# A change to a kernel

A Trainium2 kernel in Tile for eight cores. Each change is traced through the code before it is run; then its result is given, and at the end why.

## The inputs

From the reference program:

~~~python
D_MODEL = 1024
BATCH = 1
SEQ = 256
DEPTH = 2
CHUNK = 64
QBLK = 128
N_ATTN_HEADS = 8
ATTN_HEAD_DIM = 64
N_IDX_HEADS = 8
IDX_HEAD_DIM = 64
TOPK_MAX = 256
N_GLA_HEADS = 4
GLA_HEAD_K = 64
GLA_HEAD_V = 128
GLA_GATE_RANK = 16
GLA_GATE_TAU = 16.0
D_FF = 2816
PLE_DIM = 256
EPS = 1e-6
ATTN_W = N_ATTN_HEADS * ATTN_HEAD_DIM
IDX_Q_W = N_IDX_HEADS * IDX_HEAD_DIM
GLA_K_W = N_GLA_HEADS * GLA_HEAD_K
GLA_V_W = N_GLA_HEADS * GLA_HEAD_V
SPLIT_SIZES = (ATTN_W, ATTN_W, ATTN_W, IDX_Q_W, IDX_HEAD_DIM, N_IDX_HEADS,
               GLA_K_W, GLA_K_W, GLA_V_W, GLA_V_W, GLA_GATE_RANK, D_MODEL, D_MODEL)
W_IN = 5720
kernel_name = "hybrid_dsa_gla_macaron_ple"
_drawn_inputs = setup_float32
def setup_float32(seed: int = 0) -> dict:
    key = jax.random.key(0)
    ks = jax.random.split(key, 24)
    nrm = lambda k, shape, fan: jax.random.normal(k, shape, jnp.float32) * (fan ** -0.5)
    gain = lambda k, shape: 1.0 + 0.01 * jax.random.normal(k, shape, jnp.float32)
    L = DEPTH
    return {
        "x": jax.random.normal(ks[0], (BATCH, SEQ, D_MODEL), jnp.float32),
        "p": jax.random.normal(ks[1], (DEPTH, BATCH, SEQ, PLE_DIM), jnp.float32),
        "w_in": nrm(ks[2], (L, D_MODEL, W_IN), D_MODEL),
        "gla_gate_w2": nrm(ks[3], (L, GLA_GATE_RANK, GLA_K_W), GLA_GATE_RANK),
        "gla_gate_b": 0.1 * jax.random.normal(ks[4], (L, GLA_K_W), jnp.float32),
        "gla_norm": gain(ks[5], (L, GLA_HEAD_V)),
        "w_branch_a": nrm(ks[6], (L, ATTN_W, D_MODEL), ATTN_W),
        "w_branch_b": nrm(ks[7], (L, GLA_V_W, D_MODEL), GLA_V_W),
        "w_out": nrm(ks[8], (L, D_MODEL, D_MODEL), D_MODEL),
        "norm_ff1": gain(ks[9], (L, D_MODEL)),
        "norm_mix": gain(ks[10], (L, D_MODEL)),
        "norm_ff2": gain(ks[11], (L, D_MODEL)),
        "norm_ple": gain(ks[12], (L, D_MODEL)),
        "ff1_w_gate": nrm(ks[13], (L, D_MODEL, D_FF), D_MODEL),
        "ff1_w_up": nrm(ks[14], (L, D_MODEL, D_FF), D_MODEL),
        "ff1_w_down": nrm(ks[15], (L, D_FF, D_MODEL), D_FF),
        "ff2_w_gate": nrm(ks[16], (L, D_MODEL, D_FF), D_MODEL),
        "ff2_w_up": nrm(ks[17], (L, D_MODEL, D_FF), D_MODEL),
        "ff2_w_down": nrm(ks[18], (L, D_FF, D_MODEL), D_FF),
        "ple_w_proj": nrm(ks[19], (L, PLE_DIM, D_MODEL), PLE_DIM),
        "ple_w_gate": nrm(ks[20], (L, D_MODEL, D_MODEL), D_MODEL),
        "norm_final": gain(ks[21], (D_MODEL,)),
    }
def setup_float32(seed=0):
    import zlib
    import numpy as np
    out = dict(_drawn_inputs(seed))
    spreads = {}
    factors = {'gla_gate_b': 3.043,
     'gla_norm': 8.0,
     'norm_ff1': 4.909,
     'norm_mix': 3.511,
     'norm_ff2': 8.0,
     'norm_ple': 8.0,
     'norm_final': 5.49}
    for name, (base, spread) in spreads.items():
        noise = np.random.default_rng([zlib.crc32(name.encode()), seed]).standard_normal(out[name].shape)
        drawn = base * np.exp(spread * noise) if base else spread * noise
        out[name] = __import__('jax').numpy.asarray(drawn.astype(out[name].dtype))
    for name, factor in factors.items():
        out[name] = (out[name] * factor).astype(out[name].dtype)
    return out
def setup_inputs():
    return {k: jnp.asarray(v).astype(jnp.bfloat16) for k, v in setup_float32(0).items()}
~~~

## The kernel

This version passes the check below. Parts that the changes do not touch are left out, as marked.

~~~python
import ml_dtypes
import numpy as np
import concourse.bass as bass
from concourse import mybir
BF = mybir.dt.bfloat16
FP = mybir.dt.float16
F32 = mybir.dt.float32
I32 = mybir.dt.int32
AF = mybir.ActivationFunctionType
OP = mybir.AluOpType
AX = mybir.AxisListType
G = [list(range(8))]
ALL = ("core_a", "core_b", "hbm")
L, S, D, R8, NR = 2, 256, 1024, 8, 32
FT = D // 128
DFF = 352
KT = ((0, 128), (128, 128), (256, 96))
EPS = 1e-6
NEG = -1.0e30
INADM = -2.0e30
O_AQ, O_AK, O_AV, O_IQ, O_IK, O_IW = 0, 512, 1024, 1536, 2048, 2112
O_GQ, O_GK, O_GV, O_GR, O_GA, O_MA, O_MB = 2120, 2376, 2632, 3144, 3656, 3672, 4696
# ... lines 23 to 63 left out
def kernel(tc, ins, outs):
# ... lines 65 to 73 left out
    with tc.sbuf_pool(name="const", bufs=1) as cp, tc.sbuf_pool(name="wts", bufs=2) as wp, \
            tc.sbuf_pool(name="act", bufs=1) as ap, tc.psum_pool(name="ps", bufs=7) as pp, tc.psum_pool(name="wps", bufs=1) as wpp:
        def ps(name):
            return pp.tile([128, 512], F32, name=name, tag="ps")
        def T(shape, dt, name, bufs=None):
            return ap.tile(shape, dt, name=name, tag=name, **({"bufs": bufs} if bufs else {}))
        xrow = cp.tile([32, D], BF, name="xrow")
        nc.sync.dma_start(out=xrow[:], in_=ins["x"][0, :, :])
        idb = cp.tile([128, 128], BF, name="idb")
        nc.scalar.dma_start(out=idb[:], in_=d_idb[:, :])
        NV = 4 * L + 1
        grow1 = cp.tile([L * 8, 128], BF, name="grow1")
# ... lines 86 to 89 left out
        def want(key, shape, bufs, parts):
            def alloc():
                if key not in Wt:
                    Wt[key] = wp.tile(shape, BF, name=key[0] + "_t", tag=key[0] if key[0] not in ("g1", "g2") else "g", bufs=bufs)
                return Wt[key]
            for cost, fn in parts:
                queue.append((cost, key, alloc, fn))
        def pump(anchor, us):
            while queue and us > 0:
                cost, _, alloc, fn = queue.pop(0)
                last[0] = anchor
                us -= cost
                t = alloc()
                for d in fn(t):
                    if anchor is not None:
                        tc.add_manual_dep(d.ins, anchor.ins.name, mybir.DependencyInfo(
                            mybir.DependencyClass.Sync, mybir.DependencyReason.DATA), reason="pace")
        last = [None]
        def W(key):
            while any(q[1] == key for q in queue):
                pump(last[0], 0.01)
            return Wt[key]
        def kp(ap_):
            return ap_.rearrange("(k p) f -> p k f", p=128)
        def ff_gu(l, f):
            def half(nm, off, k0):
                def fn(t):
                    return [nc.sync.dma_start(out=t[:, k0:k0 + 4, off:off + DFF],
                                              in_=kp(ins[f"{f}_w_{nm}"][l, :, :])[:, k0:k0 + 4, :])]
                return fn
            want(("gu", l, f), [128, 8, 2 * DFF], 3,
                 [(1.1, half("gate", 0, 0)), (1.1, half("gate", 0, 4)), (1.1, half("up", DFF, 0)), (1.1, half("up", DFF, 4))])
        def ff_dn(l, f):
            src = ins[f"{f}_w_down"]
            want(("dn", l, f), [128, 3, D], 2, [
                (1.5, lambda t: [nc.sync.dma_start(out=t[:, 0:2, :], in_=src[l, 0:256, :].rearrange("(k p) f -> p k f", p=128))]),
                (0.6, lambda t: [nc.sync.dma_start(out=t[0:96, 2, :], in_=src[l, 256:352, :])])])
        def mix_idx(l):
            w = ins["w_in"]
            want(("wik", l), [128, 8, 136], 2, [(0.8, lambda t: [
                nc.sync.dma_start(out=t[:, :, 64:136], in_=kp(w[l, :, O_IK:O_IK + 72]))])])
            want(("wiq", l), [128, 8, 512], 2, [(3.2, lambda t: [
                nc.sync.dma_start(out=t[:], in_=kp(w[l, :, O_IQ:O_IQ + 512]))])])
        def mix_own(l):
            w = ins["w_in"]
            def cols(off, n, at, mul=None):
                m = n if mul is None else mul
                def fn(t):
                    return [nc.sync.dma_start(out=t[:, :, at:at + n], in_=kp(w[l, :, bass.ds(off, n)]))]
                return fn
# ... lines 140 to 149 left out
        def mix_out(l):
            want(("wbr", l), [128, 8, 128], 2, [(1.5, lambda t: [
                nc.sync.dma_start(out=t[0:64, :, :], in_=ins["w_branch_a"][l, :, :].rearrange("(r p) f -> p r f", p=64)),
                nc.sync.dma_start(out=t[64:128, :, :], in_=ins["w_branch_b"][l, :, :].rearrange("(r p) f -> p r f", p=64))])])
            want(("wo", l), [128, D], 2, [(0.8, lambda t: [nc.sync.dma_start(out=t[:], in_=ins["w_out"][l, :, :])])])
        def ple(l):
            want(("pw", l), [128, 2, D], 1, [(1.5, lambda t: [
                nc.sync.dma_start(out=t[:], in_=kp(ins["ple_w_proj"][l, :, :]))])])
            want(("pg", l), [128, 8, D], 1, [
                (1.5, (lambda k: lambda t: [nc.sync.dma_start(out=t[:, k:k + 2, :], in_=kp(ins["ple_w_gate"][l, :, :])[:, k:k + 2, :])])(k))
                for k in (0, 2, 4, 6)])
# ... lines 161 to 170 left out
        epst = cp.tile([128, 1], F32, name="epst")
        nc.vector.memset(epst[:], EPS)
        one16 = cp.tile([128, 64], FP, name="one16")
        nc.vector.memset(one16[:], 1.0)
        mhalf = cp.tile([128, 2], F32, name="mhalf")
        nc.gpsimd.memset(mhalf[:], -0.5)
        pwarm = wpp.tile([128, 512], F32, name="pwarm")
        onesw = cp.tile([128, 512], BF, name="onesw")
        nc.vector.memset(onesw[:], 1.0 / D)
        onesm = onesw[:, 0:128]
        nrow = cp.tile([32, 128], BF, name="nrow")
        nc.vector.memset(nrow[:], 0.0)
        w2 = cp.tile([33, L, 64], BF, name="w2")
        nc.vector.memset(w2[:], 0.0)
        grow2 = cp.tile([(NV - L) * 8, 128], BF, name="grow2")
# ... lines 186 to 192 left out
        id16 = cp.tile([128, 128], FP, name="id16")
        idf = cp.tile([128, 128], F32, name="idf")
        c16 = cp.tile([128, 2, 512], FP, name="c16")
        c32 = cp.tile([128, 304], F32, name="c32")
        adm = cp.tile([32, 256], BF, name="adm")
        gaT = cp.tile([33, S], FP, name="gaT")
        nc.gpsimd.memset(gaT[:], 0.0)
        nc.gpsimd.memset(gaT[32:33, :], 1.0)
        prow = cp.tile([32, L, 256], BF, name="prow")
        sel16 = cp.tile([128, 32], FP, name="sel16")
        idn = cp.tile([32, 32], BF, name="idn")
        gnT = cp.tile([128, 32], F32, name="gnT")
        pT = cp.tile([128, 2 * L, NR], BF, name="pT")
        causal2, bmask = c32[:, 0:256], c32[:, 288:304]
        def late_loads(anchor):
            pump(anchor, 2.0)
            dep(nc.sync.dma_start(out=id16[:], in_=d_id[:, :]), anchor)
            dep(nc.sync.dma_start(out=c16[:], in_=d16[:, :].rearrange("p (b f) -> p b f", b=2)), anchor)
            dep(nc.sync.dma_start(out=c32[:], in_=d32[:, :]), anchor)
            dep(nc.sync.dma_start(out=adm[:], in_=dadm[bass.ds(pid, 1), :, :].rearrange("o p f -> (o p) f")), anchor)
            dep(nc.sync.dma_start(out=prow[:], in_=ins["p"][:, 0, :, :].rearrange("l r f -> r l f")), anchor)
        def dep(d, anchor):
            tc.add_manual_dep(d.ins, anchor.ins.name, mybir.DependencyInfo(
                mybir.DependencyClass.Sync, mybir.DependencyReason.DATA), reason="pace")
        with tc.manual_schedule(engines={mybir.EngineType.PE, mybir.EngineType.Activation, mybir.EngineType.DVE, mybir.EngineType.Pool}):
            xps = []
            for j in range(2):
                xp = pp.tile([128, 1024], BF, name="xp", tag="ps")
# ... lines 221 to 223 left out
            gp1 = pp.tile([128, 1024], BF, name="gp", tag="ps")
            nc.tensor.transpose(gp1[:, 0:L * 8], grow1[:], idb[0:L * 8, 0:L * 8])
            gains = cp.tile([128, NV, 8], F32, name="gains")
            nc.vector.tensor_copy(gains[:, 0:L].rearrange("p a b -> p (a b)"), gp1[:, 0:L * 8])
            def setup_gains():
                gp2 = pp.tile([128, 1024], BF, name="gp", tag="ps")
                n2 = (NV - L) * 8
                nc.tensor.transpose(gp2[:, 0:n2], grow2[:], idb[0:n2, 0:n2])
                nc.tensor.transpose(gp2[:, 128:160], nrow[:], idb[0:32, 0:32])
                nc.vector.tensor_copy(gains[:, L:].rearrange("p a b -> p (a b)"), gp2[:, 0:n2])
                nc.vector.tensor_scalar(gnT[:], gp2[:, 128:160], 0.5, None, OP.mult)
            def setup_rest():
                ppp = pp.tile([128, 1024], BF, name="ppp", tag="ps")
                for k in range(2 * L):
                    nc.tensor.transpose(ppp[:, k * NR:(k + 1) * NR], prow[:, k // 2, (k % 2) * 128:(k % 2 + 1) * 128], idb[0:32, 0:32])
                nc.vector.tensor_copy(idf[:], id16[:])
                nc.vector.tensor_copy(sel16[:], c32[:, 256:288])
                nc.vector.tensor_scalar(idn[:], idb[0:32, 0:32], NEG, None, OP.mult)
                nc.vector.tensor_copy(pT[:].rearrange("p a b -> p (a b)"), ppp[:, 0:2 * L * NR])
            XT = [128, 4, NR]
            def flat(t):
                return t[:].rearrange("p a b -> p (a b)")
            def warm(n):
                for _ in range(n):
                    nc.tensor.matmul(pwarm[:], onesm, onesw[:], start=True, stop=True)
            cur = {}
            def scales(gi):
                g2 = T([128, FT, NR], F32, "g2")
                nc.gpsimd.tensor_tensor(g2[:], gains[:, gi].unsqueeze(2).to_broadcast([128, FT, NR]),
                                        cur["rs"][:].unsqueeze(1).to_broadcast([128, FT, NR]), OP.mult)
                cur["g2"] = g2
                cur["irs"] = inv_scale(cur["rs"])
            def row_scale(xs):
                ss = ps("ss")
                for j in range(2):
                    sq = T(XT, BF, f"sq{j}")
                    nc.scalar.activation(flat(sq), xs[j], AF.Square)
                    for k in range(4):
                        nc.tensor.matmul(ss[:, 0:NR], onesm, sq[:, k, :], start=(j + k == 0), stop=(j * 4 + k == FT - 1))
                return finish_scale(ss)
            def finish_scale(ss):
                ln = T([128, NR], F32, "ln")
                nc.scalar.activation(ln[:], ss[:, 0:NR], AF.Ln, bias=epst[:, 0:1])
                rs = T([128, NR], F32, "rs", 2)
                nc.scalar.activation(rs[:], ln[:], AF.Exp, scale=-0.5)
                return rs
            def inv_scale(rs):
                irs = T([128, NR], F32, "irs", 2)
                nc.vector.reciprocal(irs[:], rs[:])
                return irs
            def norm(ys, pool_sq=False, scale_first=False, fill=None):
                xg = [T(XT, FP, f"xg{j}") for j in range(2)]
                sq = [T(XT, BF, f"sq{j}") for j in range(2)]
                def gain(j):
                    nc.vector.tensor_tensor(xg[j][:], ys[j].rearrange("p (a b) -> p a b", b=NR), cur["g2"][:, 4 * j:4 * j + 4], OP.mult)
                def square(j):
                    if pool_sq and j == 1:
                        nc.scalar.preload_act_table_set("natural_log_exp_and_others")
                        nc.gpsimd.tensor_tensor(flat(sq[j]), ys[j], ys[j], OP.mult)
                    else:
                        nc.scalar.activation(flat(sq[j]), ys[j], AF.Square)
                for j in range(2):
                    for fn in ((square, gain) if scale_first else (gain, square)):
                        fn(j)
                ss = ps("ss")
                for j in range(2):
                    if fill and j == 0:
                        fill(0, xg)
                    for k in range(4):
                        nc.tensor.matmul(ss[:, 0:NR], onesm, sq[j][:, k, :], start=(j + k == 0), stop=(j * 4 + k == FT - 1))
                    if fill and j == 0:
                        fill(1, xg)
                return xg, finish_scale(ss)
            def factor(rs):
                f = T([128, NR], F32, "f")
                a = nc.vector.tensor_tensor(f[:], rs[:], cur["irs"][:], OP.mult)
                cur["rs"] = rs
                return f, a
            def keep(ys):
                xn = []
                for j in range(2):
                    t = T([128, 128], F32, f"x{j}", 2)
                    nc.vector.tensor_copy(t[:], ys[j])
                    xn.append(t)
                return xn
            class Block:
                def __init__(self, tiles, reduce):
                    self.n = 2 if reduce else 0
                    self.red = [T([128, R8, 128], FP, f"red{j}", 2) for j in range(self.n)]
                    self.dst = [t[:] for t in self.red] + tiles
                    self.cm = tc.collective(replica_groups=G, shared_outs=self.dst, sems=len(self.dst))
                    self.cc = self.cm.__enter__()
                def put(self, i, src, **kw):
                    inc = self.cc.remote_dma_broadcast_einops(self.dst[i], src, remote_sem=self.cc.sems[i], **kw)
                    self.cc.wait_inc(self.cc.sems[i], inc, acquire=[self.dst[i]])
                def send(self, i, src):
                    self.put(self.n + i, src, repeat="R p f -> S p R f")
                def scatter(self, j, src):
                    self.put(j, src, rearrange="R p S f -> S p R f")
                def close(self):
                    self.cm.__exit__(None, None, None)
            def ff_bufs():
                st = {"hT": [T([128, R8, 4, NR], FP, f"hT{j}", 2) for j in range(2)], "fall": T([128, R8, NR], F32, "fall", 2)}
                return st, [t[:].rearrange("p a b c -> p a (b c)") for t in st["hT"]] + [st["fall"][:]]
            def mix_bufs():
                st = {"hT": [T([128, R8, 4, NR], FP, f"hT{j}", 2) for j in range(2)], "ik": T([128, R8, NR], F32, "ik"),
                      "mall": T([32, R8, 256], BF, "mall"), "oall": T([128, R8, S], FP, "oall"), "oaall": T([64, R8, S], FP, "oaall")}
                h = [t[:].rearrange("p a b c -> p a (b c)") for t in st["hT"]]
                return st, [h[0], st["ik"][:], h[1], st["mall"][:], st["oall"][H], st["oaall"][:]]
            def end_bufs():
                t = wp.tile([32, R8, D], BF, name="ofin", tag="pg", bufs=1)
                return {"out": t}, [t[:, :, 512 * j:512 * j + 512] for j in range(2)]
            H = slice(64, 128)
            def advance(bufs):
                cur["blk"].close()
                cur["st"], tiles = bufs()
                cur["blk"] = Block(tiles, True)
            def reduce_rows(emit, xs, us, filler=None):
                blk = cur["blk"]
                dst = blk.red
                srcs = [emit(0), emit(1)]
                for j in range(2):
                    blk.scatter(j, srcs[j][0][:].rearrange("p s a b -> p s (a b)"))
                if us:
                    pump(srcs[1][1], us)
                ys = []
                for j in range(2):
                    y = ps("ysum")
                    nc.tensor.matmul(y[:, 0:128], idf[:], xs[j][:], start=True, stop=False)
                    ys.append(y)
                if filler:
                    filler()
                warm(1 if filler else 4)
                for j in range(2):
                    for r in range(R8):
                        nc.tensor.matmul(ys[j][:, 0:128], id16[:], dst[j][:, r, :], start=False, stop=(r == R8 - 1))
                return [y[:, 0:128] for y in ys]
            def evac(dst, pst, f0, nf, scale, eng):
                o = dst[:, :, f0:f0 + nf, :].rearrange("p s k r -> p k s r")
                i = pst[:, 0:nf * 256].rearrange("p (k s r) -> p k s r", k=nf, s=R8)
                for k in range(nf):
                    if eng == "act":
                        a = nc.scalar.activation(o[:, k], i[:, k], AF.Copy, scale=scale)
                    else:
                        a = nc.vector.tensor_scalar(o[:, k], i[:, k], scale, None, OP.mult)
                return a
            GROUPS = (((0, 2, "act"), (2, 2, "dve")), ((0, 2, "act"), (2, 1, "dve"), (3, 1, "act")))
            def partial(j, mm, scale):
                src = T([128, R8, 4, NR], FP, f"asrc{j}")
                psts = [ps("pd") for _ in GROUPS[j]]
                if j == 0:
                    for b in range(2):
                        mm(psts[b][:, 0:256], 2 * b, (0, 1))
                for b, (f0, nf, eng) in enumerate(GROUPS[j]):
                    for kk in range(nf):
                        mm(psts[b][:, kk * 256:(kk + 1) * 256], 4 * j + f0 + kk, (2,) if j == 0 and kk == 0 else (0, 1, 2))
                    a = evac(src, psts[b], f0, nf, scale, eng)
                return src, a
            def v3(t, n=256):
                return t[:, 0:n].rearrange("p (a b) -> p a b", b=NR)
            def ffn(l, f, ys, us, us2, gnext, bufs, nwarm, first=False, filler=None):
                gu = W(("gu", l, f))
                if first:
# ... lines 387 to 415 left out
                def mms(w_, c, half):
                    c0, cn = KT[c]
                    if (w_, c) not in pt:
                        pt[w_, c] = ps("pgu")
                    for k in range(4 * half, 4 * half + 4):
                        nc.tensor.matmul(v3(pt[w_, c])[0:cn], gu[:, k, w_ * DFF + c0:w_ * DFF + c0 + cn], hT[k // 4][:, :, k % 4, :],
                                         start=(k == 0), stop=(k == FT - 1))
                def gate(c):
                    cn = KT[c][1]
                    sg = T([128, S], F32, f"sg{c}")
                    if first:
                        nc.scalar.activation(sg[0:cn, :], pt[0, c][0:cn, 0:256], AF.Silu)
                        return sg
                    nc.vector.tensor_tensor(sg[0:cn, :], pt[0, c][0:cn, 0:256], fa[0:cn, :], OP.mult)
                    nc.scalar.activation(sg[0:cn, :], sg[0:cn, :], AF.Silu)
                    nc.vector.tensor_tensor(sg[0:cn, :], sg[0:cn, :], fa[0:cn, :], OP.mult)
                    return sg
                def up(c, sg):
                    cn = KT[c][1]
                    nc.vector.scalar_tensor_tensor(aT[0:cn, c, :], pt[1, c][0:cn, 0:256], 1.0 / 16, sg[0:cn, :], OP.mult, OP.mult)
# ... lines 436 to 446 left out
                for c, sgc in ((1, sg1), (2, sg2)):
                    for half in range(2):
                        mms(1, c, half)
                    up(c, sgc)
                nc.scalar.preload_act_table_set("natural_log_exp_and_others")
                dn = W(("dn", l, f))
                if f == "ff1":
                    wik = W(("wik", l))
                    nc.gpsimd.tensor_copy(wik[:, :, 0:64], wik[:, :, 64:128])
                def mm(o, ft, cs):
                    for c in cs:
                        cn = KT[c][1]
                        nc.tensor.matmul(o, dn[0:cn, c, ft * 128:(ft + 1) * 128], aT[0:cn, c, :], start=(c == 0), stop=(c == 2))
                if first:
                    setup_rest()
                return reduce_rows(lambda j: partial(j, mm, 8.0), xs, us2, filler)
            def mixer(l, ys):
                blk, st_ = cur["blk"], cur["st"]
                send = blk.send
                hT, ik, mall, oall, oaall = (st_[n] for n in ("hT", "ik", "mall", "oall", "oaall"))
                wik, wiq = W(("wik", l)), W(("wiq", l))
                pik = ps("pik")
                def fill(j, xg):
                    warm(1)
                    if j == 1:
                        for k in range(4):
                            nc.tensor.matmul(pik[:, 0:NR], wik[:, k, 0:128], xg[0][:, k, :], start=(k == 0), stop=False)
                xg, rs = norm(ys, scale_first=True, fill=fill)
                h = lambda k: xg[k // 4][:, k % 4, :]
                hTk = lambda k: hT[k // 4][:, :, k % 4, :]
                ikl = T([128, NR], F32, "ikl")
                for k in range(4, FT):
                    nc.tensor.matmul(pik[:, 0:NR], wik[:, k, 0:128], h(k), start=False, stop=(k == FT - 1))
                xf = [T(XT, F32, f"xf{j}") for j in range(2)]
                for j in range(2):
                    nc.vector.tensor_tensor(xf[j][:], ys[j].rearrange("p (a b) -> p a b", b=NR), cur["g2"][:, 4 * j:4 * j + 4], OP.mult)
                fr, fop = factor(rs)
                iop = nc.vector.tensor_tensor(ikl[:], pik[:, 0:NR], fr[:], OP.mult)
                hs = [T(XT, FP, f"h{j}") for j in range(2)]
                for j in range(2):
                    nc.vector.tensor_tensor(hs[j][:], xf[j][:], fr[:].unsqueeze(1).to_broadcast(XT), OP.mult)
                send(1, ikl[:])
                send(0, flat(hs[0]))
                send(2, flat(hs[1]))
                scales(2 * L + l)
                pump(iop, 5.4 if l == 0 else 6.0)
                win = W(("win", l))
                xs = keep(ys)
                piw = ps("piw")
                for k in range(FT):
                    for j in range(4):
                        nc.tensor.matmul(piw[32 * j:32 * j + 32, 0:8], h(k), wik[:, k, 128:136], start=(k == 0), stop=(k == FT - 1),
                                         tile_position=(0, 32 * j), skip_group_check=True)
                wsel = T([128, 16], F32, "wsel")
                iwv = T([128, 2], F32, "iwv")
                for j in range(2):
                    nc.vector.scalar_tensor_tensor(wsel[:, 8 * j:8 * j + 8], piw[:, 0:8], 512.0 ** -0.5, bmask[:, 8 * j:8 * j + 8],
                                                   OP.mult, OP.mult, accum_out=iwv[:, j:j + 1])
                wab, wsg = T([128, 1], F32, "wab"), T([128, 1], F32, "wsg")
                selw = T([128, 32], FP, "selw")
                piq = ps("piq")
                for pr in range(4):
                    for k in range(FT):
                        nc.tensor.matmul(piq[:, pr * NR:(pr + 1) * NR], wiq[:, k, pr * 128:(pr + 1) * 128], h(k),
                                         start=(k == 0), stop=(k == FT - 1))
                iq = T([128, 128], F32, "iq")
                nc.scalar.copy(iq[:], piq[:, 0:128])
# ... lines 514 to 519 left out
                def proj(pst, c0, n, ks, m0=0):
                    for k in ks:
                        nc.tensor.matmul(v3(pst)[0:n], win[:, k, c0:c0 + n], hTk(k), start=(k == 0), stop=(k == FT - 1))
                pI = ps("pI")
                def score(lhs, rhs, start, stop):
                    for g in range(2):
                        nc.tensor.matmul(pI[32 * g:32 * g + 32, 0:128], lhs, rhs[:, 128 * g:128 * g + 128], start=start, stop=stop,
                                         tile_position=(0, 32 * g), skip_group_check=True)
# ... lines 528 to 583 left out
                def rows(b):
                    for k in range(FT):
                        nc.tensor.matmul(prw[:, b * 256:(b + 1) * 256], hR[:, k, 4 * b:4 * b + 4, :].rearrange("p a b -> p (a b)"),
                                         win[:, k, 256:512], start=(k == 0), stop=(k == FT - 1))
                E = T([128, 2, 512], F32, "E")
# ... lines 589 to 594 left out
                rows(1)
                pm = ps("pm")
                def gates(j, ks_):
                    for k in ks_:
                        nc.tensor.matmul(v3(pm[:, j * 256:(j + 1) * 256]), wm[:, k, 128 * j:128 * j + 128], hTk(k),
                                         start=(k == 0), stop=(k == FT - 1))
                prv = prw[:].rearrange("p (b f) -> p b f", b=2)
                v = T([128, 2, 192], FP, "v")
# ... lines 603 to 606 left out
                qe, ke = T([128, 2, 128], F32, "qe"), T([128, 2, 128], F32, "ke")
                qo, ko = T([128, 2, 64], FP, "qo"), T([128, 2, 64], FP, "ko")
                qs, ks = T([128, 128], FP, "qs"), T([128, 128], FP, "ks")
                nc.gpsimd.tensor_tensor(qe[H], q2, E[H, :, 0:128], OP.mult)
                nc.gpsimd.tensor_tensor(ks[H], k2[:, 0, :], E[H, 0, 384:512], OP.mult)
                send(3, msk[:])
                pump(mop, 3.7 if l == 0 else 2.9)
                nc.gpsimd.tensor_tensor(qs[H], q2[:, 1, :], E[H, 1, 384:512], OP.mult)
                nc.vector.tensor_tensor(ke[H], k2, E[H, :, 128:256], OP.mult)
                pls = [ps("pl0"), ps("pl1")]
                qblk = ((1, 128, 256), (0, 0, 128))
                ksT, st = T([128, 64], FP, "ksT"), T([128, 128], FP, "st")
                AT = T([128, 2, 128], FP, "AT")
                nmx, sm, rsm, ssq, rst = (T([128, 2], F32, n) for n in ("nmx", "sm", "rsm", "ssq", "rst"))
                P, PT = T([128, 384], FP, "P"), T([128, 384], FP, "PT")
                Dg = T([128, 2, 128], FP, "Dg")
                junk = T([128, 128], F32, "junk")
                sgr, ob = T([128, 2, 64], F32, "sgr"), T([128, 2, 64], FP, "ob")
                osrc, oasrc = T([128, S], FP, "osrc"), T([64, S], FP, "oasrc")
                thg = T([128, 512], F32, "thg")
                wm, wbr, wo = W(("wm", l)), W(("wbr", l)), W(("wo", l))
                for b, o, n in qblk:
                    nc.tensor.matmul(pls[b][:, 0:n], qT[0:64, b * 128:(b + 1) * 128], kT[0:64, 0:n], start=True, stop=False,
                                     skip_group_check=True)
                def mask():
                    for b, o, n in qblk:
                        for r in range(4):
                            nc.tensor.matmul(pls[b][32 * r:32 * r + 32, 0:n], idn[:], mall[:, 4 * b + r, 0:n],
                                             start=False, stop=True, tile_position=(0, 32 * r), skip_group_check=True)
                def row_max():
                    for b, o, n in qblk:
                        nc.vector.tensor_reduce(nmx[:, b:b + 1], pls[b][:, 0:n], AX.X, OP.max, negate=True)
                def expo():
                    for b, o, n in qblk:
                        nc.scalar.activation(P[:, o:o + n], pls[b][:, 0:n], AF.Exp, bias=nmx[:, b:b + 1], accum_out=sm[:, b:b + 1])
                nc.scalar.copy(v[:], prv[:, :, 0:192])
                pks = pp.tile([128, 1024], FP, name="pks", tag="ps")
# ... lines 644 to 663 left out
                po = ps("po")
                nc.tensor.matmul(po[:, 0:128], AT[:, 0, :], v[:, 0, 64:192], start=True, stop=True)
                nc.tensor.matmul(po[:, 128:256], AT[:, 1, :], v[:, 1, 64:192], start=True, stop=False)
                nc.tensor.matmul(po[:, 128:256], qs[H, :], st[H], start=False, stop=True)
                gates(0, range(2))
                ppt0, ppt1 = ps("ppt0"), ps("ppt1")
                for j in range(2):
                    nc.tensor.matmul(ppt1[:, j * 128:(j + 1) * 128], P[:, (j + 1) * 128:(j + 2) * 128], id16[:], start=True, stop=True)
                nc.tensor.matmul(ppt0[:, 0:128], P[:, 0:128], id16[:], start=True, stop=True)
                def inv_sum(b):
                    nc.vector.reciprocal(rsm[:, b:b + 1], sm[:, b:b + 1])
                    nc.vector.tensor_scalar(Dg[:, b, :], id16[:], rsm[:, b:b + 1], None, OP.mult)
                pov, prb = ps("pov"), ps("prb")
                rbc = T([64, S], F32, "rbc")
                def spread(b):
                    c = slice(b * 128, (b + 1) * 128)
                    nc.tensor.matmul(prb[0:64, c], one16[:], Dg[:, b, :], start=True, stop=True)
                    nc.scalar.copy(rbc[:, c], prb[0:64, c])
                inv_sum(1)
                nc.vector.tensor_copy(PT[:, 128:384], ppt1[:, 0:256])
                nc.scalar.copy(PT[:, 0:128], ppt0[:, 0:128])
                spread(1)
                inv_sum(0)
                for b in range(2):
                    nc.scalar.activation(junk[:], po[:, b * 128:(b + 1) * 128], AF.Square, scale=128.0 ** -0.5, accum_out=ssq[:, b:b + 1])
                nc.vector.tensor_scalar(ssq[:], ssq[:], EPS, None, OP.add)
                nc.gpsimd.tensor_tensor(rst[:], ssq[:], mhalf[:], OP.pow)
                gates(0, range(2, 4))
                nc.tensor.matmul(pov[0:64, 128:256], v[:, 0, 0:64], PT[:, 128:256], start=True, stop=False)
                nc.tensor.matmul(pov[0:64, 128:256], v[:, 1, 0:64], PT[:, 256:384], start=False, stop=True)
                nc.tensor.matmul(pov[0:64, 0:128], v[:, 0, 0:64], PT[:, 0:128], start=True, stop=True)
                spread(0)
                for b in (1, 0):
                    c = slice(b * 128, (b + 1) * 128)
                    nc.vector.tensor_tensor(oasrc[:, c], pov[0:64, c], rbc[:, c], OP.mult)
                send(5, oasrc[:])
                for b in range(2):
                    nc.vector.scalar_tensor_tensor(ob[:, b, :], po[:, b * 128:b * 128 + 64], rst[:, b:b + 1], sgr[:, b, :], OP.mult, OP.mult)
                gates(0, range(4, 8))
                nc.scalar.activation(thg[:, 0:256], pm[:, 0:256], AF.Tanh, scale=0.5)
                gates(1, range(2))
                pbt = pp.tile([128, 1024], FP, name="pbt", tag="ps")
                for b in range(2):
                    nc.tensor.transpose(pbt[64:128, b * 128:(b + 1) * 128], ob[:, b, :], id16[:])
                gates(1, range(2, 8))
                gop = nc.scalar.activation(osrc[H, :], pbt[H, 0:256], AF.Copy, scale=gnT[H, l:l + 1])
                send(4, osrc[H])
                advance(ff_bufs)
                nc.scalar.activation(thg[:, 256:512], pm[:, 256:512], AF.Tanh, scale=0.5)
                pump(gop, 4.3 if l == 0 else 3.6)
                nc.scalar.preload_act_table_set("natural_log_exp_and_others")
                m1 = [T([128, S], FP, f"m1{j}") for j in range(2)]
                pya = ps("pya")
                for r in range(R8):
                    nc.tensor.matmul(pya[:, 0:256], wbr[0:64, r, :], oaall[:, r, :], start=(r == 0), stop=(r == R8 - 1))
                nc.vector.scalar_tensor_tensor(m1[0][:], thg[:, 0:256], 1.0, pya[:, 0:256], OP.add, OP.mult)
                pyb = ps("pyb")
                for r in range(R8):
                    nc.tensor.matmul(pyb[:, 0:256], wbr[H, r, :], oall[H, r, :], start=(r == 0), stop=(r == R8 - 1))
                nc.vector.scalar_tensor_tensor(m1[1][:], thg[:, 256:512], 1.0, pyb[:, 0:256], OP.add, OP.mult)
                src = [T([128, R8, 4, NR], FP, f"asrc{j}") for j in range(2)]
                pds = [ps("pd") for _ in range(4)]
                for b in range(4):
                    for kk in range(2):
                        ft = 2 * b + kk
                        nc.tensor.matmul(pds[b][:, kk * 256:(kk + 1) * 256], wo[:, ft * 128:(ft + 1) * 128], m1[0][:],
                                         start=(kk == 0), stop=False, skip_group_check=True)
                def emit(j):
                    for b in (2 * j, 2 * j + 1):
                        for kk in range(2):
                            ft = 2 * b + kk
                            nc.tensor.matmul(pds[b][:, kk * 256:(kk + 1) * 256], wo[:, ft * 128:(ft + 1) * 128], m1[1][:],
                                             start=False, stop=True, skip_group_check=True)
                        a = evac(src[j], pds[b], 2 * (b % 2), 2, 0.5, "dve" if b % 2 == 0 else "act")
                    return src[j], a
                return reduce_rows(emit, xs, 0)
            def ple_proj(l):
                pw = W(("pw", l))
                ppe = ps("ppe")
                for ft in range(FT):
                    for k in range(2):
                        nc.tensor.matmul(ppe[:, ft * NR:(ft + 1) * NR], pw[:, k, ft * 128:(ft + 1) * 128], pT[:, 2 * l + k, :],
                                         start=(k == 0), stop=(k == 1))
                pe = T([128, 256], F32, "pe")
                nc.scalar.activation(pe[:], ppe[:, 0:256], AF.Copy, scale=0.5)
                cur["pe"] = pe
            def ple_stage(l, ys):
                pgw = W(("pg", l))
                pe = cur["pe"]
                pgts = [ps("pgt"), ps("pgt")]
                def part(i, hs):
                    for j in range(2):
                        for ft in range(4):
                            for k in range(4):
                                nc.tensor.matmul(pgts[j][:, ft * NR:(ft + 1) * NR],
                                                 pgw[:, 4 * i + k, (4 * j + ft) * 128:(4 * j + ft + 1) * 128],
                                                 hs[i][:, k, :], start=(i + ft + k == 0), stop=(i == 1 and k == 3),
                                                 skip_group_check=True)
                hs, rs = norm(ys, scale_first=True, fill=lambda j, hs: part(0, hs) if j else None)
                part(1, hs)
                nc.scalar.preload_act_table_set("silu_and_others")
                fr, _ = factor(rs)
                if l + 1 < L:
                    scales(l + 1)
                ths = []
                for j in range(2):
                    pgt = pgts[j]
                    th = T([128, 128], F32, f"th{j}")
                    nc.vector.tensor_tensor(th[:].rearrange("p (a b) -> p a b", b=NR), v3(pgt, 128),
                                            fr[:].unsqueeze(1).to_broadcast(XT), OP.mult)
                    nc.scalar.activation(th[:], th[:], AF.Tanh, scale=0.5)
                    ths.append(th)
                xn = []
                for j in range(2):
                    nc.vector.scalar_tensor_tensor(ths[j][:], ths[j][:], 1.0, pe[:, 128 * j:128 * j + 128], OP.add, OP.mult)
                    t = T([128, 128], F32, f"xn{j}")
                    nc.vector.tensor_tensor(t[:], ys[j], ths[j][:], OP.add)
                    xn.append(t)
                warm(5)
                return xn
            ys = [t[:, 0:128] for t in xps]
            cur["st"], tiles = ff_bufs()
            cur["blk"] = Block(tiles[0:2], False)
            for l in range(L):
                ys = ffn(l, "ff1", ys, 3.9 if l == 0 else 8.0, 2.7, L + l, mix_bufs, 7 if l == 0 else 3, first=(l == 0))
                ys = mixer(l, ys)
                ys = ffn(l, "ff2", ys, 8.0, 5.8, 3 * L + l, ff_bufs if l + 1 < L else (lambda: ({}, [])), 2, filler=lambda: ple_proj(l))
                ys = [t[:] for t in ple_stage(l, ys)]
            cur["blk"].close()
            cur["st"], tiles = end_bufs()
            cur["blk"] = Block(tiles, False)
            xgs = []
            sqs = []
            for j in range(2):
                sq = T(XT, BF, f"sq{j}")
                if j == 0:
                    nc.scalar.activation(flat(sq), ys[j], AF.Square)
                else:
                    nc.scalar.preload_act_table_set("natural_log_exp_and_others")
                    nc.vector.tensor_tensor(flat(sq), ys[j], ys[j], OP.mult)
                sqs.append(sq)
                xg = T(XT, F32, f"xf{j}")
                nc.vector.tensor_tensor(xg[:], ys[j].rearrange("p (a b) -> p a b", b=NR),
                                        gains[:, 4 * L, 4 * j:4 * j + 4].unsqueeze(2).to_broadcast(XT), OP.mult)
                xgs.append(xg)
            pfs = [ps("pf"), ps("pf")]
            for k in range(4):
                nc.tensor.transpose(pfs[0][0:32, k * 128:(k + 1) * 128], xgs[0][:, k, :], idf[:])
            ss = ps("ss")
            for k in range(FT):
                nc.tensor.matmul(ss[0:32, 0:1], sqs[k // 4][:, k % 4, :], onesm[:, 0:1], start=(k == 0), stop=(k == FT - 1))
            for k in range(4):
                nc.tensor.transpose(pfs[1][0:32, k * 128:(k + 1) * 128], xgs[1][:, k, :], idf[:])
            rr = T([32, 2], F32, "rr")
            nc.scalar.activation(rr[:, 0:1], ss[0:32, 0:1], AF.Ln, bias=epst[0:32, 0:1])
            nc.scalar.activation(rr[:, 1:2], rr[:, 0:1], AF.Exp, scale=-0.5)
            orow = T([32, D], BF, "orow")
            oall = cur["st"]["out"]
            nc.scalar.activation(orow[:, 0:512], pfs[0][0:32, :], AF.Copy, scale=rr[:, 1:2])
            nc.vector.tensor_scalar(orow[:, 512:1024], pfs[1][0:32, :], rr[:, 1:2], None, OP.mult)
            for j in range(2):
                cur["blk"].send(j, orow[:, 512 * j:512 * j + 512])
            cur["blk"].close()
            for j in range(2):
                nc.sync.dma_start(out=out[0].rearrange("(a r) f -> r a f", r=32)[:, :, 512 * j:512 * j + 512],
                                  in_=oall[:, :, 512 * j:512 * j + 512])
~~~

## The check

Each version is built for the chip and then run in the instruction-level simulator with its race detector on. The run must end, and the outputs must be finite and agree with the reference within bounds. A version can fail by a data race, a semaphore race, a deadlock, NaN or inf, wrong values, a read of memory that it has not written, or a refusal by the build. The simulator fills memory that was never written with NaN and refuses most reads of bytes that still belong to an earlier tile. Tile gives a tile its slot at its first write; tiles of one tag take their slots in the order in which the code first writes them, while other ready work may be reordered; a deadlock over slots is found when the kernel is built. The race detector takes semaphore waits and drains, with what follows from them, as order. Queue order serves between TensorE's matmuls and transposes, except in the row-tile case below; on another engine it does not order a compute instruction's write after an earlier compute instruction's read, whatever the distance. It also counts as data races, when nothing orders them, two engines on one PSUM bank and 32-partition quadrant, reads included; two matmuls from different row tiles of one tiling mode into one bank and quadrant; and two Pool instructions in which different Q7 cores both read or both write the same 16 partitions, the cores being counted from each operand's start partition. A wait on an engine's compute instruction covers its earlier compute instructions. Most reads of SBUF or PSUM bytes last written under another tensor's name are refused, padding included.

## Change 1, to the kernel above

~~~diff
--- before.py
+++ after.py
@@ -467,8 +467,9 @@
                 wik, wiq = W(("wik", l)), W(("wiq", l))
                 pik = ps("pik")
                 def fill(j, xg):
-                    warm(1)
-                    if j == 1:
+                    if j == 0:
+                        warm(1)
+                    else:
                         for k in range(4):
                             nc.tensor.matmul(pik[:, 0:NR], wik[:, k, 0:128], xg[0][:, k, :], start=(k == 0), stop=False)
                 xg, rs = norm(ys, scale_first=True, fill=fill)
@@ -489,7 +490,7 @@
                 send(0, flat(hs[0]))
                 send(2, flat(hs[1]))
                 scales(2 * L + l)
-                pump(iop, 5.4 if l == 0 else 6.0)
+                pump(iop, 6.0)
                 win = W(("win", l))
                 xs = keep(ys)
                 piw = ps("piw")
@@ -610,7 +611,7 @@
                 nc.gpsimd.tensor_tensor(qe[H], q2, E[H, :, 0:128], OP.mult)
                 nc.gpsimd.tensor_tensor(ks[H], k2[:, 0, :], E[H, 0, 384:512], OP.mult)
                 send(3, msk[:])
-                pump(mop, 3.7 if l == 0 else 2.9)
+                pump(mop, 3.5 if l == 0 else 2.9)
                 nc.gpsimd.tensor_tensor(qs[H], q2[:, 1, :], E[H, 1, 384:512], OP.mult)
                 nc.vector.tensor_tensor(ke[H], k2, E[H, :, 128:256], OP.mult)
                 pls = [ps("pl0"), ps("pl1")]
@@ -681,11 +682,13 @@
                     nc.scalar.copy(rbc[:, c], prb[0:64, c])
                 inv_sum(1)
                 nc.vector.tensor_copy(PT[:, 128:384], ppt1[:, 0:256])
+                def square_sum(b):
+                    nc.scalar.activation(junk[:], po[:, b * 128:(b + 1) * 128], AF.Square, scale=128.0 ** -0.5, accum_out=ssq[:, b:b + 1])
+                square_sum(0)
                 nc.scalar.copy(PT[:, 0:128], ppt0[:, 0:128])
                 spread(1)
                 inv_sum(0)
-                for b in range(2):
-                    nc.scalar.activation(junk[:], po[:, b * 128:(b + 1) * 128], AF.Square, scale=128.0 ** -0.5, accum_out=ssq[:, b:b + 1])
+                square_sum(1)
                 nc.vector.tensor_scalar(ssq[:], ssq[:], EPS, None, OP.add)
                 nc.gpsimd.tensor_tensor(rst[:], ssq[:], mhalf[:], OP.pow)
                 gates(0, range(2, 4))
@@ -700,17 +703,16 @@
                 for b in range(2):
                     nc.vector.scalar_tensor_tensor(ob[:, b, :], po[:, b * 128:b * 128 + 64], rst[:, b:b + 1], sgr[:, b, :], OP.mult, OP.mult)
                 gates(0, range(4, 8))
-                nc.scalar.activation(thg[:, 0:256], pm[:, 0:256], AF.Tanh, scale=0.5)
-                gates(1, range(2))
+                gates(1, range(6))
                 pbt = pp.tile([128, 1024], FP, name="pbt", tag="ps")
                 for b in range(2):
                     nc.tensor.transpose(pbt[64:128, b * 128:(b + 1) * 128], ob[:, b, :], id16[:])
-                gates(1, range(2, 8))
+                gates(1, range(6, 8))
                 gop = nc.scalar.activation(osrc[H, :], pbt[H, 0:256], AF.Copy, scale=gnT[H, l:l + 1])
                 send(4, osrc[H])
                 advance(ff_bufs)
-                nc.scalar.activation(thg[:, 256:512], pm[:, 256:512], AF.Tanh, scale=0.5)
-                pump(gop, 4.3 if l == 0 else 3.6)
+                nc.scalar.activation(thg[:], pm[:], AF.Tanh, scale=0.5)
+                pump(gop, 4.2)
                 nc.scalar.preload_act_table_set("natural_log_exp_and_others")
                 m1 = [T([128, S], FP, f"m1{j}") for j in range(2)]
                 pya = ps("pya")
@@ -723,17 +725,17 @@
                 nc.vector.scalar_tensor_tensor(m1[1][:], thg[:, 256:512], 1.0, pyb[:, 0:256], OP.add, OP.mult)
                 src = [T([128, R8, 4, NR], FP, f"asrc{j}") for j in range(2)]
                 pds = [ps("pd") for _ in range(4)]
-                for b in range(4):
-                    for kk in range(2):
-                        ft = 2 * b + kk
-                        nc.tensor.matmul(pds[b][:, kk * 256:(kk + 1) * 256], wo[:, ft * 128:(ft + 1) * 128], m1[0][:],
-                                         start=(kk == 0), stop=False, skip_group_check=True)
+                def gated(i, bs):
+                    for b in bs:
+                        for kk in range(2):
+                            nc.tensor.matmul(pds[b][:, kk * 256:(kk + 1) * 256], wo[:, (2 * b + kk) * 128:(2 * b + kk + 1) * 128], m1[i][:],
+                                             start=(i + kk == 0), stop=(i == 1), skip_group_check=True)
+                gated(0, (0, 1, 2))
                 def emit(j):
+                    if j == 1:
+                        gated(0, (3,))
+                    gated(1, (2 * j, 2 * j + 1))
                     for b in (2 * j, 2 * j + 1):
-                        for kk in range(2):
-                            ft = 2 * b + kk
-                            nc.tensor.matmul(pds[b][:, kk * 256:(kk + 1) * 256], wo[:, ft * 128:(ft + 1) * 128], m1[1][:],
-                                             start=False, stop=True, skip_group_check=True)
                         a = evac(src[j], pds[b], 2 * (b % 2), 2, 0.5, "dve" if b % 2 == 0 else "act")
                     return src[j], a
                 return reduce_rows(emit, xs, 0)
@@ -751,16 +753,17 @@
                 pgw = W(("pg", l))
                 pe = cur["pe"]
                 pgts = [ps("pgt"), ps("pgt")]
-                def part(i, hs):
-                    for j in range(2):
+                def part(i, hs, js):
+                    for j in js:
                         for ft in range(4):
                             for k in range(4):
                                 nc.tensor.matmul(pgts[j][:, ft * NR:(ft + 1) * NR],
                                                  pgw[:, 4 * i + k, (4 * j + ft) * 128:(4 * j + ft + 1) * 128],
                                                  hs[i][:, k, :], start=(i + ft + k == 0), stop=(i == 1 and k == 3),
                                                  skip_group_check=True)
-                hs, rs = norm(ys, scale_first=True, fill=lambda j, hs: part(0, hs) if j else None)
-                part(1, hs)
+                hs, rs = norm(ys, scale_first=True, fill=lambda j, hs: part(0, hs, (0,)) if j else None)
+                part(0, hs, (1,))
+                part(1, hs, (0, 1))
                 nc.scalar.preload_act_table_set("silu_and_others")
                 fr, _ = factor(rs)
                 if l + 1 < L:
@@ -776,6 +779,7 @@
                 xn = []
                 for j in range(2):
                     nc.vector.scalar_tensor_tensor(ths[j][:], ths[j][:], 1.0, pe[:, 128 * j:128 * j + 128], OP.add, OP.mult)
+                for j in range(2):
                     t = T([128, 128], F32, f"xn{j}")
                     nc.vector.tensor_tensor(t[:], ys[j], ths[j][:], OP.add)
                     xn.append(t)
@@ -787,37 +791,35 @@
             for l in range(L):
                 ys = ffn(l, "ff1", ys, 3.9 if l == 0 else 8.0, 2.7, L + l, mix_bufs, 7 if l == 0 else 3, first=(l == 0))
                 ys = mixer(l, ys)
-                ys = ffn(l, "ff2", ys, 8.0, 5.8, 3 * L + l, ff_bufs if l + 1 < L else (lambda: ({}, [])), 2, filler=lambda: ple_proj(l))
+                ys = ffn(l, "ff2", ys, 8.0, 4.3, 3 * L + l, ff_bufs if l + 1 < L else (lambda: ({}, [])), 2, filler=lambda: ple_proj(l))
                 ys = [t[:] for t in ple_stage(l, ys)]
             cur["blk"].close()
             cur["st"], tiles = end_bufs()
             cur["blk"] = Block(tiles, False)
-            xgs = []
-            sqs = []
+            xgs = [T(XT, F32, f"xf{j}") for j in range(2)]
+            sqs = [T(XT, BF, f"sq{j}") for j in range(2)]
+            nc.scalar.activation(flat(sqs[0]), ys[0], AF.Square)
+            nc.scalar.preload_act_table_set("natural_log_exp_and_others")
+            nc.vector.tensor_tensor(flat(sqs[1]), ys[1], ys[1], OP.mult)
             for j in range(2):
-                sq = T(XT, BF, f"sq{j}")
-                if j == 0:
-                    nc.scalar.activation(flat(sq), ys[j], AF.Square)
-                else:
-                    nc.scalar.preload_act_table_set("natural_log_exp_and_others")
-                    nc.vector.tensor_tensor(flat(sq), ys[j], ys[j], OP.mult)
-                sqs.append(sq)
-                xg = T(XT, F32, f"xf{j}")
-                nc.vector.tensor_tensor(xg[:], ys[j].rearrange("p (a b) -> p a b", b=NR),
+                nc.vector.tensor_tensor(xgs[j][:], ys[j].rearrange("p (a b) -> p a b", b=NR),
                                         gains[:, 4 * L, 4 * j:4 * j + 4].unsqueeze(2).to_broadcast(XT), OP.mult)
-                xgs.append(xg)
-            pfs = [ps("pf"), ps("pf")]
-            for k in range(4):
-                nc.tensor.transpose(pfs[0][0:32, k * 128:(k + 1) * 128], xgs[0][:, k, :], idf[:])
             ss = ps("ss")
             for k in range(FT):
                 nc.tensor.matmul(ss[0:32, 0:1], sqs[k // 4][:, k % 4, :], onesm[:, 0:1], start=(k == 0), stop=(k == FT - 1))
-            for k in range(4):
-                nc.tensor.transpose(pfs[1][0:32, k * 128:(k + 1) * 128], xgs[1][:, k, :], idf[:])
+            pfs = [ps("pf") for _ in range(4)]
+            for k in range(FT):
+                nc.tensor.transpose(pfs[k // 2][0:32, (k % 2) * 128:(k % 2 + 1) * 128], xgs[k // 4][:, k % 4, :], idf[:])
             rr = T([32, 2], F32, "rr")
             nc.scalar.activation(rr[:, 0:1], ss[0:32, 0:1], AF.Ln, bias=epst[0:32, 0:1])
             nc.scalar.activation(rr[:, 1:2], rr[:, 0:1], AF.Exp, scale=-0.5)
             orow = T([32, D], BF, "orow")
+            for b in range(4):
+                o, i = orow[:, 256 * b:256 * b + 256], pfs[b][0:32, 0:256]
+                if b % 2 == 0:
+                    nc.scalar.activation(o, i, AF.Copy, scale=rr[:, 1:2])
+                else:
+                    nc.vector.tensor_scalar(o, i, rr[:, 1:2], None, OP.mult)
             oall = cur["st"]["out"]
             nc.scalar.activation(orow[:, 0:512], pfs[0][0:32, :], AF.Copy, scale=rr[:, 1:2])
             nc.vector.tensor_scalar(orow[:, 512:1024], pfs[1][0:32, :], rr[:, 1:2], None, OP.mult)
~~~

### Trace

1. The diff, hunk by hunk.
- `fill` in `mixer`: one `warm(1)` instead of two; the `pik` matmuls stay at j = 1.
- `pump(iop, 6.0)`, `pump(mop, 3.5 ...)`, `pump(gop, 4.2)`, and ff2's `us2` of 4.3: pacing of weight DMAs.
- `square_sum`: block 0 moves ahead of the `PT[:, 0:128]` copy; touches `junk`, `ssq`, `po`.
- `gates(1, range(6))` and `gates(1, range(6, 8))` around `pbt`; one Tanh over `thg[:]` and `pm[:]`.
- `gated(i, bs)`: `pds[3]` gets its m1[0] part inside `emit(1)`.
- `part(i, hs, js)`: `pgts[1]` gets its first half after `norm`.
- `ple_stage`: the `xn` adds move to a second loop.
- Tail: `ss` comes before the transposes; `pfs` becomes four tiles of 256 used columns; a four-trip loop fills `orow`; the context lines after `oall = ...` remain.

2. Does `fill` lose a needed operation? `norm` calls `fill(0, xg)` and `fill(1, xg)`. At 0 it warms `pwarm`, which nobody reads; at 1 it runs k = 0..3 on `pik` with `start=(k == 0)`. The later loop `for k in range(4, FT)` continues with start=False. The sum has eight terms, and `pik` is a bank of its own. Closed.

3. Can the pacing numbers change data? `pump` pops entries in queue order and `W(key)` drains until the key is absent, so every weight is still requested before use. For l = 0 the budgets move 5.4 to 6.0, 3.7 to 3.5 and 4.3 to 4.2, and at ff2 5.8 to 4.3. A tile whose slot is taken too early could block the sync queue; the order of `want` calls is in lines left out (`mix_own` too), so the exact pop at each anchor cannot be formed. The net movement at l = 0 is at most one or two entries, and the largest change requests less. No cycle shows in the printed lines.

4. Does `square_sum(0)` read `po` before it is complete? `po[:, 0:128]` is written by the `AT[:, 0, :]` matmul, and `po[:, 128:256]` by two matmuls, all before the transposes into `ppt1`. Both Squares come later. `ssq[:, 0:1]` and `ssq[:, 1:2]` are both written before `nc.vector.tensor_scalar(ssq[:], ssq[:], EPS, ...)`, and Tile puts semaphores on those tile accesses. `junk` is never read. Closed.

5. Is `pm` whole for the single Tanh, and do the gate groups disturb each other? `gates(0, ...)` covers ranges 0-2, 2-4 and 4-8, ending with k = 7 before `gates(1, range(6))` starts. The start at j = 1, k = 0 clears the bits of the bank, but group 0 has nothing left to add; the Trainium skill's PSUM page says that the bits are cleared and not the data. `gates(1, range(6, 8))` finishes the second group. The Tanh then reads 512 columns, all written. `thg[:, 0:256]` is first read at `m1[0]`, after the Tanh. `pm` lived until the second Tanh before as well, so its slot is held no longer than that. The `ob` inputs of the two transposes are written before them. Closed.

6. Do the `pds` groups sum correctly? In `gated(0, (0, 1, 2))` with b = 0: kk = 0 has start True and clears the bank, kk = 1 has start False and overwrites since its columns' bits are clear. `emit(0)` runs `gated(1, (0, 1))`: `i + kk` is 1 or 2, so both add. `emit(1)` runs `gated(0, (3,))`, with start on kk = 0, then `gated(1, (2, 3))`. All eight regions hold two terms before `evac`. The indices (2b+kk)*128 run from 0 to 896, inside `wo`. Slots: `pya`, `pyb` and four `pds` make six of seven; the `ysum` tiles come after `pya` and `pyb` are consumed by the `m1` instructions, which precede the m1[1] matmuls. Closed.

7. Does splitting `part` break the accumulation or the slots? First writes run `ss`, `pgts[0]`, then `pgts[1]`. For j = 1, i = 0, ft = 0, k = 0 the start is True on its own bank; for ft = 1..3 start is False over cleared columns. `part(1, hs, (0, 1))` adds k = 0..3 everywhere, ending with stop. Each output has eight terms. With two `ysum` tiles live the count is five slots of seven. The `xn` loop split only groups DVE operations; each `ths[j]` is written before its add. Closed.

8. Tail, inputs. `sqs[0]` is written by ACT and `sqs[1]` by DVE from `ys`; `xgs[j]` both by DVE. `ss` takes eight matmuls with start at k = 0. All have a writer before their reads, and their tags `sq0`, `sq1`, `xf0`, `xf1` match shapes and dtypes of earlier uses. Closed.

9. Tail, `pfs`. The writer is `nc.tensor.transpose(pfs[k // 2][0:32, (k % 2) * 128:(k % 2 + 1) * 128], ...)`. k = 0 writes pfs[0] columns 0:128, k = 1 writes pfs[0] 128:256, k = 2 writes pfs[1] 0:128, k = 3 pfs[1] 128:256, k = 7 ends pfs[3] at 128:256. So each tile has 256 written columns of 512. `ss` plus four `pf` are five slots. The new loop reads `pfs[b][0:32, 0:256]`: all written. `orow` gets columns 0, 256, 512 and 768 onward, complete.

10. Is anything else reading `pfs`? The diff keeps, as unchanged context, `nc.scalar.activation(orow[:, 0:512], pfs[0][0:32, :], AF.Copy, scale=rr[:, 1:2])` and `nc.vector.tensor_scalar(orow[:, 512:1024], pfs[1][0:32, :], ...)`. The first reads columns 0:512 of pfs[0] on partitions 0..31. Columns 256:512 have no writer under this tile: only k = 0 and k = 1 target it. The slot was rotated through many `ps` tiles, so those bytes last belong to an earlier tile's name, or were never written. The check refuses such a read whichever it is.

11. What if the read were allowed? `orow[:, 256:512]` would be overwritten with leftover PSUM data and `orow[:, 512:768]` with features 256..511, since pfs[1] now holds k = 2, 3. The output would be wrong as well, but that can only be seen at the end, after step 10's read. The double write of `orow` by ACT and DVE is ordered by Tile's tracking. The `send` calls come after both.

12. Forecast. Every hunk before the tail closes on its printed lines, with a small residue for pacing against unseen queue entries. The leftover pair of evacuations reads the upper half of pfs[0], which no instruction writes, on every schedule and on every core. It precedes the send and the comparison, so the run should stop on a read of another tile's bytes, ahead of any wrong value.

Verdict before the run: it reads memory that it has not written, or goes out of bounds (chance of passing: 2 in 100).

### Result

The version read memory that it had not written, or went out of bounds.

~~~text
concourse.bass_interp.WorkerFailure: Worker process crashed during simulation: 1 (exit code 1), 2 (exit code 1), 3 (exit code 1), 4 (exit code 1), 5 (exit code 1), 6 (exit code 1), 7 (exit code 1), 8 (exit code 1)
Worker 1 raised RuntimeError: Attempt to read data for psum tensor pf_2226 (id: 140) accessed memory that's potentially conflicting with
- pd_2016 (line 77, id: 128)
(The other workers' errors are in this exception's `raised`, and on stderr.)
~~~

## Trying a fix

Step 10 found this fault. The message's `pf_2226` is `pfs[0]`, read over 512 columns by the leftover ScalarE copy although transposes k = 0 and 1 write only 0:256; `pd_2016` is an earlier `pd` tile of tag `ps`, whose bytes remain in 256:512. The leftover pair must go; the loop already fills `orow`.

~~~diff
--- before.py
+++ after.py
@@ -822,6 +822,4 @@
                     nc.vector.tensor_scalar(o, i, rr[:, 1:2], None, OP.mult)
             oall = cur["st"]["out"]
-            nc.scalar.activation(orow[:, 0:512], pfs[0][0:32, :], AF.Copy, scale=rr[:, 1:2])
-            nc.vector.tensor_scalar(orow[:, 512:1024], pfs[1][0:32, :], rr[:, 1:2], None, OP.mult)
             for j in range(2):
                 cur["blk"].send(j, orow[:, 512 * j:512 * j + 512])
~~~

The four-trip loop reads only columns 0:256 of each `pf` tile, all written by two transposes, and fills all 1024 columns of `orow` in feature order before the sends. Deleting the two lines adds no tile, bank or semaphore. What remains is whatever the first fault hid in the tail, and the pacing changes; the run had already built and reached the tail, so a deadlock over slots is unlikely. Chance of passing: 93 in 100.

The patched version passed the check.

The run confirms that deleting the pair cures the fault; the patched version was not run on a chip. The patch adds no order, gives up nothing of the change, and leaves no other place to mend. One identification goes beyond the message. "`pf_2226` is `pfs[0]`": `pfs[1]` has the same name and the same unwritten half.

## Why change 1 failed

The deciding rule is the check's refusal of bytes last written under another tensor's name. All these tiles share the tag `ps`, so a fresh `pf` tile takes a slot whose old bytes still belong to an earlier tile until they are written. Before the change the pair was sound: two tiles took four transposes each, 4 × 128 = 512 columns. With two per tile, the DVE read of `pfs[1]` crosses into unwritten columns just as the ScalarE read of `pfs[0]` does.

A chip would be harmed too (not run): by the code, `orow[:, 256:512]` and `orow[:, 768:1024]` would take leftover PSUM data, `orow[:, 512:768]` features 256..511, and `send` would broadcast them.

The trace in hindsight. Step 10 decided it, resting on the column count in step 9. Step 11's second fault, wrong values in `orow`, comes from the same two lines; the patched version lacks them. Step 3 rested on the left-out lines and guessed "at most one or two entries"; it also left out that at l = 1 the `pump(gop, ...)` budget moves from 3.6 to 4.2. The patched version keeps the changed `pump` budgets and the reordered `gated`, `part` and `square_sum` code, so the simulator pass settles those doubts for the check, not for the chip.

To carry over. When a change splits PSUM tiles into more, less filled ones and adds new evacuations, check that every old full-width read of those tiles is gone, and count the written columns against each read that remains.
